# A change to a kernel

A Trainium2 kernel in Tile. Each change is traced through the code before it is run; then its result is given, and at the end why.

## The inputs

From the reference program:

~~~python
D_MODEL = 1024
BATCH = 1
SEQ = 512
DEPTH = 2
GRID_W = 64
NA_HEADS = 8
NA_HEAD_DIM = 64
NA_WIDTH = NA_HEADS * NA_HEAD_DIM
NA_ROWS = 8
NA_COLS = 16
Q_BLOCK_COLS = 16
KEY_BAND_COLS = Q_BLOCK_COLS + NA_COLS
N_COL_BLOCKS = GRID_W // Q_BLOCK_COLS
F_GROUPS = 4
F_GROUP_DIM = 128
F_WIDTH = F_GROUPS * F_GROUP_DIM
IN_COLS = 3 * NA_WIDTH + F_WIDTH + 2 * D_MODEL
D_FF = 2816
RMS_EPS = 1e-6
kernel_name = "hybrid_na_fnet_macaron_encoder"
_drawn_inputs = setup_inputs
def setup_inputs(seed: int = 0) -> dict:
    key = jax.random.key(seed)
    ks = jax.random.split(key, 20)
    L, D, F = DEPTH, D_MODEL, D_FF
    def w(k, shape, fan_in, mult=1.0):
        return jax.random.normal(k, shape, jnp.float32) * (mult * fan_in ** -0.5)
    def gain(k, shape):
        return 1.0 + 0.05 * jax.random.normal(k, shape, jnp.float32)
    return {
        "x": jax.random.normal(ks[0], (BATCH, SEQ, D), jnp.float32),
        "ffn1_norm": gain(ks[1], (L, D)),
        "ffn1_w_in": w(ks[2], (L, D, 2 * F), D),
        "ffn1_w_out": w(ks[3], (L, F, D), F),
        "mix_norm": gain(ks[4], (L, D)),
        "mix_w_in": w(ks[5], (L, D, IN_COLS), D),
        "mix_gate_bias": 0.1 * jax.random.normal(ks[6], (L, 2, D), jnp.float32),
        "na_rpb": 0.5 * jax.random.normal(ks[7], (L, NA_HEADS, 2 * NA_ROWS - 1, 2 * NA_COLS - 1), jnp.float32),
        "na_w_out": w(ks[8], (L, NA_WIDTH, D), NA_WIDTH),
        "f_w_out": w(ks[9], (L, F_WIDTH, D), F_WIDTH),
        "mix_w_o": w(ks[10], (L, D, D), D),
        "ffn2_norm": gain(ks[11], (L, D)),
        "ffn2_w_in": w(ks[12], (L, D, 2 * F), D),
        "ffn2_w_out": w(ks[13], (L, F, D), F),
        "final_norm": gain(ks[14], (D,)),
    }
def setup_inputs(seed=0):
    import zlib
    import numpy as np
    out = dict(_drawn_inputs(seed))
    spreads = {}
    factors = {'mix_gate_bias': 2.792}
    for name, (base, spread) in spreads.items():
        noise = np.random.default_rng([zlib.crc32(name.encode()), seed]).standard_normal(out[name].shape)
        drawn = base * np.exp(spread * noise) if base else spread * noise
        out[name] = __import__('jax').numpy.asarray(drawn.astype(out[name].dtype))
    for name, factor in factors.items():
        out[name] = (out[name] * factor).astype(out[name].dtype)
    return out
~~~

## The kernel

This version passes the check below. Parts that the changes do not touch are left out, as marked.

~~~python
from contextlib import ExitStack, nullcontext
import numpy as np
import concourse.bass as bass
import concourse.tile as tile
from concourse import mybir
from concourse._compat import with_exitstack
F32 = mybir.dt.float32
F32R = mybir.dt.float32r
BF16 = mybir.dt.bfloat16
I32 = mybir.dt.int32
AF = mybir.ActivationFunctionType
ALU = mybir.AluOpType
AX = mybir.AxisListType
P = 128
D = 1024
T = 512
L = 2
DT = D // P
TB = T // P
FF = 2816
FT = FF // P
ROWS, GW, CB = 8, 64, 8
NH, DH = 8, 64
EPS = 1e-6
NEG = -1.0e30
WARM = 9
AHEAD = 2
ORDER = (1, 5, 2, 6, 7, 3, 4)
FETCH = 8
BAND = (0, 1, 3, 4)
NB = 5
CHUNK = (((0, 1, 10), (2, 3, 4, 5), (6, 7, 8, 9)), ((11, 12, 13), (14, 15, 16, 17), (18, 19, 20, 21)))
PLACE = {f: (h, c, i) for h in range(2) for c in range(3) for i, f in enumerate(CHUNK[h][c])}
def _granules():
    names, at = [], {}
    def put(*key):
        at[key] = len(names)
        names.append(key)
# ... lines 39 to 73 left out
GRAN, GRAN_AT = _granules()
# ... lines 75 to 77 left out
):
    nc = tc.nc
    V, S, G, PE = nc.vector, nc.scalar, nc.gpsimd, nc.tensor
    cp = ctx.enter_context(tc.tile_pool(name="cp", bufs=1))
    sp = ctx.enter_context(tc.tile_pool(name="sp", bufs=1))
    np_ = ctx.enter_context(tc.tile_pool(name="np", bufs=1))
    wp = ctx.enter_context(tc.tile_pool(name="wp", bufs=1))
    kp = ctx.enter_context(tc.tile_pool(name="kp", bufs=1))
    pp = ctx.enter_context(tc.tile_pool(name="pp", bufs=8, space=bass.MemoryType.PSUM))
    dp = ctx.enter_context(tc.tile_pool(name="dp", bufs=2, space=bass.MemoryType.DRAM))
    uid = [0]
    def nm(s):
        uid[0] += 1
        return f"{s}_{uid[0]}"
    def slot(dt=F32, s="k", shape=(4, 256)):
        return kp.tile([P, *shape], dt, tag="k", name=nm(s), bufs=23)
    def hilo(s):
        t = slot(F32R, s, (2, T))
        return t[:, 0, :], t[:, 1, :]
    def bank(s="ps"):
        return pp.tile([P, T], F32, tag="ps", name=nm(s))
    def pair(s="ps"):
        return [bank(s), bank(s)]
    x = cp.tile([P, TB, D], F32, tag="x", name="x")
    gn = cp.tile([P, 6 * DT], F32, tag="gn", name="gn")
    idents = cp.tile([P, 2, P], F32, tag="ident", name="ident")
    ident, mirror = idents[:, 0, :], idents[:, 1, :]
    ones = cp.tile([P, 1], F32, tag="ones", name="ones")
# ... lines 106 to 110 left out
    for _ in range(WARM):
        PE.matmul(pw, warm[:, 0:P], warm, start=True, stop=True)
    class Raw:
        def __init__(self, key, n=1024, plus=None):
            self.key, self.n, self.plus, self.t = key, n, plus, None
        def load(self, parts=1):
            if self.t is None:
                self.t = raw_pool[0](self.n)
                for c in range(0, self.n, self.n // parts):
                    cs = slice(c, c + self.n // parts)
                    nc.sync.dma_start(out=self.t[:, cs], in_=wst[GRAN_AT[self.key]][:, cs])
                if self.plus:
                    G.dma_start(out=self.t, in_=wst[GRAN_AT[self.plus]][:, 0 : self.n], accum_op=ALU.add)
    class Item:
        def __init__(self, raw, add=None, neg=False, stage=0, parts=1, pieces=1, then=None):
            self.raw, self.add, self.neg, self.stage, self.parts = raw, add, neg, stage, parts
            self.pieces, self.then = pieces, then
        def load(self):
            self.raw.load(self.pieces)
            if self.add:
                self.add.load()
        def summed(self):
            if self.add:
                V.tensor_tensor(self.raw.t, self.raw.t, self.add.t, ALU.add)
                self.add = None
        def prep(self, nxt):
            n = self.raw.n
            hi = wp.tile([P, 1024], F32R, tag="whi", name=nm("whi"), bufs=3)[:, 0:n]
            lo = wp.tile([P, 1024], F32R, tag="wlo", name=nm("wlo"), bufs=3)[:, 0:n]
            t = self.raw.t
            self.summed()
            if self.neg:
                S.activation(hi, t, AF.Copy, scale=-1.0)
                self.last = V.scalar_tensor_tensor(lo, t, -1.0, hi.bitcast(F32), ALU.mult, ALU.subtract)
            else:
                for c in range(0, n, n // self.parts):
                    cs = slice(c, c + n // self.parts)
                    S.activation(hi[:, cs], t[:, cs], AF.Copy)
                    if nxt:
                        nxt.summed()
                    self.last = V.tensor_tensor(lo[:, cs], t[:, cs], hi[:, cs].bitcast(F32), ALU.subtract)
            if self.then:
                G.dma_start(out=t, in_=wst[GRAN_AT[self.then]][:, 0:n], accum_op=ALU.add)
            self.out = (hi, lo)
    def stage_items():
        items, st = [], 0
        def add(*a, **k):
            items.append(Item(*a, stage=st, **k))
        def strassen(s, name, idx, sizes, order, dma=False, behind=None):
            def key(q, g):
                return (s, name(q), idx, g) if g < 2 else (s, "h" + q, idx, 0)
            r = {}
            for q, q2 in (("a", None), ("b", None), ("c", "a"), ("d", "c")):
                r[q] = [Raw(key(q, g), n, q2 and key(q2, g)) for g, n in enumerate(sizes)]
            d2 = [Raw(key("d", g), n) for g, n in enumerate(sizes)]
            for m in order:
                for g in range(len(sizes)):
                    a, b, c, d = [r[q][g] for q in "abcd"]
                    if m == 1:
                        add(a, neg=True)
                    elif m == 2:
                        add(b)
                    elif m == 3:
                        add(d, None if dma else b)
                    elif m == 4:
                        add(d2[g])
                    elif m == 5:
                        add(d)
                    elif m == 6:
                        add(d, a, then=b.key if dma else None)
                    else:
                        add(c)
                for key in (behind or {}).get(m, ()):
                    add(Raw(key))
        def out_sizes(c):
            return (1024, 512) if c == 0 else (1024, 1024)
        def ffn(s):
            first = not items
            if first:
                for g in range(4):
                    add(Raw((s, "cl", g)), parts=2 if g < 2 else 1, pieces=2 if g == 0 else 1)
            for j in range(NB):
                order = (1, 2, 5, 6, 7, 3, 4) if first and j == 0 else (1, 5, 6, 2, 7, 3, 4)
                strassen(s, lambda q: q, j, (1024,) * (2 if first or j else 3), order)
            for order in ((1,), (2,), (5, 6, 7, 3), (4,)):
                for c in range(3):
                    strassen(s, lambda q: "o" + q, c, out_sizes(c), order)
        for l in range(L):
            ffn((l, 1))
            st += 1
            s = (l, 0)
            two = (1024, 1024)
            qk = [(s, "qk", g) for g in range(8)]
            strassen(s, lambda q: "u" + q, 0, two, (1, 5, 6, 2, 7, 3, 4), behind={5: qk[0:1], 6: qk[1:2], 2: qk[2:3]})
            for key in qk[3:] + [(s, "f", g) for g in range(4)]:
                add(Raw(key))
            st += 1
            for g in range(2):
                add(Raw((s, "n", 0, g)))
            for i in range(2):
                strassen(s, lambda q: "g" + q, i, two, ORDER, True)
            for g in range(2):
                add(Raw((s, "n", 1, g)))
            strassen(s, lambda q: "w" + q, 0, two, ORDER, True)
            ffn((l, 2))
        return items
    class Stream:
        def __init__(self):
            self.items = stage_items()
            self.pos = self.loaded = self.prepped = 0
            self.stage = 0
        def fetch(self, to):
            n = len(self.items)
            while self.loaded < min(to, n) and self.items[self.loaded].stage <= self.stage:
                self.items[self.loaded].load()
                self.loaded += 1
        def prep(self, to):
            n = len(self.items)
            while self.prepped < min(to, n) and self.items[self.prepped].stage <= self.stage:
                self.fetch(self.prepped + FETCH)
                ahead = self.items[self.prepped + 1 : min(self.prepped + 2, self.loaded)]
                self.items[self.prepped].prep(ahead[0] if ahead else None)
                self.prepped += 1
        def enter(self, stage):
            self.stage = stage
            self.fetch(self.prepped + FETCH)
        def finish_stage(self):
            self.prep(len(self.items))
        def next(self, ahead=AHEAD):
            self.prep(self.pos + 1 + ahead)
            it = self.items[self.pos]
            self.pos += 1
            return it.out
    ws = Stream()
    raw_pool = [None]
    def mm3(ps, lh, ll, rh, rl, start, stop, again=False):
        PE.matmul(ps, lh, rh, start=start, stop=False, skip_group_check=again)
        PE.matmul(ps, lh, rl, start=False, stop=False, skip_group_check=again)
        PE.matmul(ps, ll, rh, start=False, stop=stop, skip_group_check=again)
    def split(hi, lo, src, scale=None):
        if scale is None:
            S.activation(hi, src, AF.Copy)
            V.tensor_tensor(lo, src, hi.bitcast(F32), ALU.subtract)
            return
        S.activation(hi, src, AF.Copy, scale=scale)
        V.scalar_tensor_tensor(lo, src, scale, hi.bitcast(F32), ALU.mult, ALU.subtract)
    def small(s, n=8):
        return sp.tile([P, 8], F32, tag=s, name=nm(s), bufs=2)[:, 0:n]
    def rsqrt(ms, n):
        r, t = small("r", n), small("rt", n)
        V.tensor_single_scalar(t.bitcast(I32), ms.bitcast(I32), 1, ALU.logical_shift_right)
        V.tensor_scalar(r.bitcast(I32), t.bitcast(I32), -1.0, float(0x5F3759DF), ALU.mult, ALU.add)
        for _ in range(3):
            V.tensor_tensor(t, r, r, ALU.mult)
            V.scalar_tensor_tensor(t, t, -0.5, ms, ALU.mult, ALU.mult)
            V.scalar_tensor_tensor(r, t, 1.5, r, ALU.add, ALU.mult)
        return r
    class Norm:
        def __init__(self, idx):
            self.idx = idx
            self.mix = idx % 3 == 1
            self.ssq = small("ssq")
            self.inv = {}
            self.raw = {}
            self.due = []
            self.h = [None, None]
            self.l = [None, None]
        def squares(self, i, j, bs=(0, 1)):
            for tb in [2 * j + b for b in bs]:
                junk = sp.tile([P, T], BF16, tag="junk", name=nm("junk"), bufs=2)
                k = 4 * i + tb
                S.activation(junk, x[:, tb, i * T : (i + 1) * T], AF.Square, accum_out=self.ssq[:, k : k + 1])
        def tiles(self, i):
            if self.h[i] is None:
                self.h[i] = np_.tile([P, 4, T], F32R, tag="xh", name=nm("xh"), bufs=2)
                self.l[i] = np_.tile([P, 4, T], F32R, tag="xl", name=nm("xl"), bufs=2)
        def given(self, i, k, src):
            self.tiles(i)
            g = self.gain(4 * i + k)
            split(self.h[i][:, k, :], self.l[i][:, k, :], src, g)
            for j in range(2):
                if (i, j) not in self.raw:
                    self.raw[i, j] = slot(F32, "xr")
                V.tensor_scalar(self.raw[i, j][:, k, :], src[:, j * 256 : (j + 1) * 256], g, None, ALU.mult)
        def later(self, *quads):
            self.due += quads
        def settle(self):
            while self.due:
                self.quad(*self.due.pop(0))
        def quad(self, i, j):
            self.tiles(i)
            js = slice(j * 256, (j + 1) * 256)
            hq, lq = self.h[i][:, :, js], self.l[i][:, :, js]
            raw = self.raw[i, j] = slot(F32, "xr")
            for k2 in range(2):
                tr = bank("tr").rearrange("p (a b) -> p a b", a=2)
                for k in range(2):
                    d = (4 * i + 2 * k2 + k) * P
                    for b in range(2):
                        PE.transpose(tr[:, k, b * P : (b + 1) * P], x[:, 2 * j + b, d : d + P], ident)
                for k in range(2):
                    kt = 2 * k2 + k
                    S.activation(raw[:, kt, :], tr[:, k, :], AF.Copy, scale=self.gain(4 * i + kt))
            split(hq, lq, raw)
        def gain(self, kt):
            c = self.idx * DT + kt
            return gn[:, c : c + 1]
        def terms(self, tb):
            e, f = small("e", 1), small("ef", 1)
            V.tensor_scalar(e, self.ssq[:, tb : tb + 1], 1.0 / D, EPS, ALU.mult, ALU.add)
            V.tensor_scalar(f, e, -0.5, None, ALU.mult)
            return e, f
        def inverse(self, tb, e, f):
            b = self.ssq[:, 4 + tb : 5 + tb]
            q, mh, r, t = small("sq", 1), small("mh", 1), small("inv", 1), small("rt", 1)
            self.inv[tb] = r
            S.activation(q, b, AF.Sqrt, scale=1.0 / D, bias=e)
            yield
            V.tensor_scalar(mh, b, -0.5 / D, f, ALU.mult, ALU.add)
            V.reciprocal(r, q)
            yield
            V.tensor_scalar(t, r, r, mh, ALU.mult, ALU.mult)
            V.tensor_scalar(r, t, 1.5, r, ALU.add, ALU.mult)
            yield
        def inverses(self, a):
            ms, q, r, t = small("ms", 2), small("sq", 2), small("r", 2), small("rt", 2)
            for b in range(2):
                self.inv[a + b] = r[:, b : b + 1]
            V.tensor_tensor(ms, self.ssq[:, a : a + 2], self.ssq[:, 4 + a : 6 + a], ALU.add)
            yield
            V.tensor_scalar(ms, ms, 1.0 / D, EPS, ALU.mult, ALU.add)
            S.activation(q, ms, AF.Sqrt)
            yield
            V.reciprocal(r, q)
            yield
            V.tensor_tensor(t, r, r, ALU.mult)
            yield
            V.scalar_tensor_tensor(t, t, -0.5, ms, ALU.mult, ALU.mult)
            yield
            V.scalar_tensor_tensor(r, t, 1.5, r, ALU.add, ALU.mult)
            yield
        def rstd(self):
            ms = small("ms", 4)
            with tc.high_priority():
                V.tensor_tensor(ms, self.ssq[:, 0:4], self.ssq[:, 4:8], ALU.add)
                V.tensor_scalar(ms, ms, 1.0 / D, EPS, ALU.mult, ALU.add)
                self.r = rsqrt(ms, 4)
            if self.mix:
                pc = bank()
                PE.matmul(pc[:, 0:2], mirror, self.r[:, 3:1:-1], start=True, stop=True)
                self.rflip = small("rflip", 2)
                V.tensor_copy(self.rflip, pc[:, 0:2])
                return
            self.rh, self.r2 = small("rh", 4), small("r2", 4)
            V.tensor_single_scalar(self.rh, self.r, 0.5, ALU.mult)
            V.tensor_tensor(self.r2, self.r, self.r, ALU.mult)
        def spread(self, R):
            row = dp.tile([T], F32, tag="row", name=nm("row"))
            dst = bass.AP(tensor=row.tensor, offset=row.offset, ap=[[1, P], [P, 4]])
            G.dma_start(out=dst, in_=self.r)
            src = bass.AP(tensor=row.tensor, offset=row.offset, ap=[[0, P], [1, T]])
            G.dma_start(out=R, in_=src)
    def late_low(parts, again=False):
        for ps, lh, ll, rh, _, start, _ in parts:
            PE.matmul(ps, lh, rh, start=start, stop=False, skip_group_check=again)
            PE.matmul(ps, ll, rh, start=False, stop=False, skip_group_check=again)
        for ps, lh, _, _, rl, _, stop in parts:
            PE.matmul(ps, lh, rl, start=False, stop=stop, skip_group_check=again)
    def product(ps, acts, kts, start, stop=True, again=False, hook=None, by_block=False, ahead=AHEAD):
        h, l, off = acts
        n = (len(kts) + 1) // 2
        def granule(i, w, b):
            res = []
            for k, kt in enumerate(kts[2 * i : 2 * i + 2]):
                c, z = slice(off + b * P, off + (b + 1) * P), slice(k * T, (k + 1) * T)
                res.append((
                    ps[b], h[:, kt, c], l[:, kt, c], w[0][:, z], w[1][:, z], start and i + k == 0,
                    stop and 2 * i + k == len(kts) - 1,
                ))
            return res
        if by_block:
            w = [ws.next() for _ in range(n)]
            for b in range(2):
                for i in range(n):
                    late_low(granule(i, w[i], b), again)
            return
        for i in range(n):
            w = ws.next(AHEAD if i < n - 1 else ahead)
            if i < n - 1:
                late_low(granule(i, w, 0) + granule(i, w, 1), again)
            else:
                late_low(granule(i, w, 0), again)
                late_low(granule(i, w, 1), again)
            if hook and i == 0:
                hook()
# ... lines 406 to 420 left out
    def combo(dst, in0, in1, op, s):
        V.tensor_tensor(dst, in0, in1, op)
        return parts(dst, s)
    def parts(src, s):
        h, l = slot(F32R, s + "h"), slot(F32R, s + "l")
        split(h, l, src)
        return h, l, 0
    K4 = list(range(4))
    def snap(ps):
        t = slot(F32, "sn", (2, T))
        for b in range(2):
            S.activation(t[:, b, :], ps[b], AF.Copy)
        return t
    def less(ps, t):
        for b in range(2):
            res = V.tensor_tensor(t[:, b, :], ps[b], t[:, b, :], ALU.subtract)
        return res
    def combos(norm, t4):
        norm.tiles(0)
        norm.tiles(1)
        raw, hx, lx = norm.raw, norm.h, norm.l
        acts = {1: (hx[0], lx[0], 0), 2: (hx[1], lx[1], 0), 3: (hx[1], lx[1], 256)}
        if t4:
            acts[4] = (*t4, 0)
        def combine(m):
            if m == 5:
                V.tensor_tensor(raw[0, 0], raw[0, 0], raw[0, 1], ALU.subtract)
                acts[5] = parts(raw[0, 0], "t1")
            elif m == 7:
                V.tensor_tensor(raw[0, 1], raw[0, 1], raw[1, 1], ALU.subtract)
                acts[7] = parts(raw[0, 1], "t3")
            elif m == 6:
                V.tensor_tensor(raw[0, 0], raw[1, 1], raw[0, 0], ALU.add)
                acts[6] = parts(raw[0, 0], "t2")
            else:
                V.tensor_tensor(raw[1, 0], raw[1, 0], raw[0, 0], ALU.subtract)
                if t4:
                    split(*t4, raw[1, 0])
                else:
                    acts[4] = parts(raw[1, 0], "t4")
        return acts, combine
    def stage_ffn(norm, nxt, late):
        hx, lx = norm.h, norm.l
        at = {}
        def at_tile(h, j, c):
            if (h, j, c) not in at:
                at[h, j, c] = slot(F32, "at")
            return at[h, j, c]
        def to_at(a, j, f0, n):
            for q in range(0, n, 2):
                tr = bank("tr").rearrange("p (a b) -> p a b", a=2)
                for k in range(2):
                    for b in range(2):
                        PE.transpose(tr[:, k, b * P : (b + 1) * P], a[:, b, (q + k) * P : (q + k + 1) * P], ident)
                places = [PLACE[f0 + q + k] for k in range(2)]
                h, c, i = places[0]
                if places[1] == (h, c, i + 1):
                    S.activation(at_tile(h, j, c)[:, i : i + 2, :], tr, AF.Copy)
                else:
                    for k, (h, c, i) in enumerate(places):
                        S.activation(at_tile(h, j, c)[:, i, :], tr[:, k, :], AF.Copy)
        raw = norm.raw
        first = norm.idx == 0
        t4 = (hx[0][:, :, 256:512], lx[0][:, :, 256:512])
        pcl = [pair("cl"), pair("cl")] if first else None
        def plain(kt, w, kk, js):
            wh, wl = w
            c = slice(kk * T, (kk + 1) * T)
            i, k = divmod(kt, 4)
            parts = []
            for j in js:
                for b in range(2):
                    t = slice((2 * j + b) * P, (2 * j + b + 1) * P)
                    parts.append((pcl[j][b], hx[i][:, k, t], lx[i][:, k, t], wh[:, c], wl[:, c], kt == 0, kt == DT - 1))
            late_low(parts)
        acts, combine = combos(norm, t4)
        if first:
            for g in range(2):
                w = ws.next()
                for kk in range(2):
                    plain(2 * g + kk, w, kk, (0, 1))
            w2 = [ws.next(), ws.next()]
            for js in ((1,), (0,)):
                for g in range(2):
                    for kk in range(2):
                        plain(4 + 2 * g + kk, w2[g], kk, js)
            with tc.manual_schedule(engines={mybir.EngineType.DVE, mybir.EngineType.Activation}):
                b11, b12, b21, b22 = raw[0, 0], raw[0, 1], raw[1, 0], raw[1, 1]
                V.tensor_tensor(b11, b11, b12, ALU.subtract)
                V.tensor_tensor(b12, b12, b22, ALU.subtract)
                acts[5] = parts(b11, "t1")
                norm.squares(0, 0)
                norm.squares(1, 0)
                V.tensor_tensor(b22, b22, b11, ALU.add)
                acts[7] = parts(b12, "t3")
                V.tensor_tensor(b21, b21, b22, ALU.subtract)
                acts[6] = parts(b22, "t2")
                ws.prep(ws.pos + 3)
# ... lines 519 to 522 left out
        def plain_out():
            for j in range(2):
                th = slot(F32, "th", (2, 256))
                for b in range(2):
                    c = 2 * j + b
                    S.activation(th[:, b, :], pcl[j][b][:, 0:256], AF.Tanh, scale=norm.rh[:, c : c + 1])
                for b in range(2):
                    c = 2 * j + b
                    g, u = pcl[j][b][:, 0:256], pcl[j][b][:, 256:512]
                    V.scalar_tensor_tensor(th[:, b, :], th[:, b, :], 1.0, g, ALU.add, ALU.mult)
                    V.scalar_tensor_tensor(th[:, b, :], u, norm.r2[:, c : c + 1], th[:, b, :], ALU.mult, ALU.mult)
                late_at.append((th, j, 0, 2))
        def settle_at():
            while late_at:
                to_at(*late_at.pop(0))
        def gate(g, j):
            th = slot(F32, "th", (2, T))
            for b in range(2):
                c = 2 * j + b
                S.activation(th[:, b, :], g[:, b, :], AF.Tanh, scale=norm.rh[:, c : c + 1])
            V.scalar_tensor_tensor(th, th, 1.0, g, ALU.add, ALU.mult)
            return th
        def times(z, u, j):
            for b in range(2):
                c = 2 * j + b
                V.scalar_tensor_tensor(z[:, b, :], u[b], norm.r2[:, c : c + 1], z[:, b, :], ALU.mult, ALU.mult)
        def part(h, j, c):
            return at[h, j, c][:, 0 : len(CHUNK[0][c]), :]
        def hl(src, c, s):
            n = len(CHUNK[0][c])
            h, l = slot(F32R, s + "h"), slot(F32R, s + "l")
            split(h[:, 0:n, :], l[:, 0:n, :], src)
            return h, l, 0
        def comb(dst, in0, in1, op):
            V.tensor_tensor(dst, in0, in1, op)
            return dst
        def update(ps, i, j, sign, bs=(0, 1)):
            for b in bs:
                v = x[:, 2 * j + b, i * T : (i + 1) * T]
                V.scalar_tensor_tensor(v, ps[b], 0.25 * sign, v, ALU.mult, ALU.add)
# ... lines 563 to 575 left out
        def make(i):
            if i < len(steps) and i not in made:
                m, c, f = steps[i]
                made[i] = hl(f(), c, f"c{m}")
        def two(settle):
            pa = pair("A")
            product(pa, acts[1], K4, True)
            s1 = snap(pa)
            if settle:
                settle_at()
            pb = pair("B")
            product(pb, acts[5], K4, True)
            return pa, pb, s1, snap(pb)
        def second(s1):
            pc = pair("C")
            product(pc, acts[2], K4, True)
            less(pc, s1)
        def half_gate(g, j):
            r = R[:, j * 256 : (j + 1) * 256].unsqueeze(1).to_broadcast([P, 2, 256])
            th = slot(F32, "th", (2, 256))
            V.tensor_tensor(g, g, r, ALU.mult)
            S.activation(th, g, AF.Tanh, scale=0.5)
            V.scalar_tensor_tensor(g, th, 1.0, g, ALU.add, ALU.mult)
            return r
        def half_times(g, r, u, to, j):
            V.tensor_tensor(to, u, r, ALU.mult)
            V.tensor_tensor(at_tile(0, j, 0)[:, 0:2, :], g, to, ALU.mult)
        def first_block():
            f0 = 2
            def snap_T(ps):
                t = slot(F32, "sn", (2, 256))
                S.activation(t, ps.rearrange("p (m t) -> p m t", m=2), AF.Copy)
                return t
            def less_T(ps, t):
                V.tensor_tensor(t, ps.rearrange("p (m t) -> p m t", m=2), t, ALU.subtract)
# ... lines 611 to 658 left out
        if not first:
            R = slot(F32, "R", (2, T))[:, 0, :]
# ... lines 661 to 701 left out
        ps = {}
        for i, (m, c, _) in enumerate(steps):
# ... lines 704 to 791 left out
    def half(tb, i=None):
        c = slice(0, D) if i is None else slice(i * T, (i + 1) * T)
        return ob[tb][:, c], x[:, tb, c], gf[0][:, c], out[:, tb, c]
    def gained(tb, i):
        if tb not in ob:
            ob[tb] = slot(F32, "o", (D,))
        o_, v, g, _ = half(tb, i)
        V.tensor_tensor(o_, v, g, ALU.mult)
    def scaled(norm, tb):
        o_, _, _, to = half(tb)
        S.activation(o_, o_, AF.Copy, scale=norm.inv[tb])
        nc.sync.dma_start(out=to, in_=o_)
    def whole(norm, tb, i):
        if tb not in ob:
            ob[tb] = slot(F32, "o", (D,))
        o_, v, g, to = half(tb, i)
        V.scalar_tensor_tensor(o_, v, norm.inv[tb], g, ALU.mult, ALU.mult)
        nc.sync.dma_start(out=to, in_=o_)
    def stage_mixer(l, norm, nxt):
        mp = mix_pool[0]
        mir = mp.tile([P, P], F32R, tag="mir", name=nm("mir"), bufs=1)
        def tmp(dt=F32, s="x"):
            return mp.tile([P, T], dt, tag="tmp", name=nm(s), bufs=8)
        ch = mp.tile([P, 2, 2, P], F32R, tag="ch", name=nm("ch"), bufs=1)
        R = mp.tile([P, T], F32, tag="R", name=nm("R"), bufs=1)
# ... lines 817 to 819 left out
        dfs, rots = [], []
        def constants():
            for _ in range(2):
                dfs.append(hilo("dft"))
            rt = slot(F32, "rot", (2, T))
            for hl in range(2):
                for c in range(2):
                    tc.keep_in_program_order(G.dma_start(out=dfs[c][hl], in_=dft[hl, c]))
                src = bass.AP(tensor=rot.tensor, offset=rot.offset + hl * T, ap=[[0, P], [1, T]])
                rots.append(rt[:, hl, :])
                tc.keep_in_program_order(G.dma_start(out=rots[hl], in_=src))
        def proj_T(scale):
            ps = bank()
            wh, wl = ws.next()
            for kt in range(DT):
                c = slice(kt * P, (kt + 1) * P)
                mm3(ps, wh[:, c], wl[:, c], *xs[kt], kt == 0, kt == DT - 1)
            def out():
                t = tmp(s="q")
                V.tensor_tensor(t, ps, R, ALU.mult)
                hi, lo = hilo("q")
                split(hi, lo, t, scale)
                return hi, lo
            return out
        def proj_UV():
            acts, combine = combos(norm, None)
            pa = pair("A")
            product(pa, acts[1], K4, True)
            combine(5)
            s1 = snap(pa)
            pb = pair("B")
            product(pb, acts[5], K4, True)
            norm.settle()
            norm.rstd()
            norm.spread(R)
            combine(6)
            sb = snap(pb)
            q0 = proj_T(DH**-0.5)
            product(pa, acts[6], K4, False, again=True)
            s2 = snap(pa)
            combine(7)
            k0 = proj_T(None)
            pc = pair("C")
            product(pc, acts[2], K4, True)
            with tc.issue_after(less(pc, s1).ins):
                q[0] = q0()
            q1 = proj_T(DH**-0.5)
            combine(4)
            with tc.issue_after(ws.items[ws.prepped - 1].last.ins):
                k[0] = k0()
            product(pa, acts[7], K4, False, again=True)
            less(pa, sb)
            q[1] = q1()
            constants()
            product(pb, acts[3], K4, False, again=True)
            less(pb, s2)
            uh, ul = slot(F32R, "uh", (2, T)), slot(F32R, "ul", (2, T))
            split(uh, ul, s2)
            vt = [None] * 4
            def v_out(c, src):
                t = vt[c] = slot(F32R, "v", (2, T))
                split(t[:, 0, :], t[:, 1, :], src, norm.r[:, c : c + 1])
            for b in range(2):
                v_out(2 + b, sb[:, b, :])
            product(pa, acts[4], K4, False, again=True)
            us = []
            S.activation(mir, mirror, AF.Copy)
            for c in range(2):
                pm = bank()
                PE.matmul(pm, mir, uh[:, 1 - c, :], start=True, stop=False)
                PE.matmul(pm, mir, ul[:, 1 - c, :], start=False, stop=True)
                t = tmp(s="uf")
                S.activation(t, pm, AF.Copy, scale=norm.rflip[:, c : c + 1])
                both = []
                for op in (ALU.add, ALU.subtract):
                    w = tmp(s="ue")
                    V.scalar_tensor_tensor(w, s1[:, c, :], norm.r[:, c : c + 1], t, ALU.mult, op)
                    hi, lo = hilo("u")
                    split(hi, lo, w)
                    both.append((hi, lo))
                us.append(both)
            for b in range(2):
                v_out(b, pa[b])
            return us, vt
# ... lines 904 to 921 left out
        def four_ch(g):
            bh, bl = bt[g]
            p1, p2 = bank(), bank()
            mm3(p1[:, 0:258], ch[:, 0, 0, :], ch[:, 0, 1, :], bh[:, 0:258], bl[:, 0:258], True, True)
            mm3(p2[:, 0:256], ch[:, 1, 0, :], ch[:, 1, 1, :], bh[:, 256:512], bl[:, 256:512], True, True)
            qs = tmp(s="fq")
            V.memset(qs[:, 0:1], 0.0)
            S.activation(qs[:, 1:256], p2[:, 1:256], AF.Copy)
            y = tmp(s="fy")
            V.tensor_tensor(y[:, 0:256], p1[:, 0:256], qs[:, 0:256], ALU.subtract)
            V.tensor_copy(y[:, 256:257], p1[:, 256:257])
            V.tensor_tensor(y[:, 511:256:-1], p1[:, 1:256], qs[:, 1:256], ALU.add)
            hi, lo = hilo("y")
            yv = y.rearrange("p (r b c) -> p b r c", r=8, b=8)
            hv = hi.rearrange("p (b r c) -> p b r c", b=8, r=8)
            S.activation(hv, yv, AF.Copy)
            V.tensor_tensor(lo.rearrange("p (b r c) -> p b r c", b=8, r=8), yv, hv.bitcast(F32), ALU.subtract)
            yf.append((hi, lo))
        o, q, k, bms = [], {}, {}, {}
        def proj_q(hp):
            q[hp] = proj_T(DH**-0.5)()
        def proj_k(hp):
            k[hp] = proj_T(None)()
        def bias_for(hp):
            bms[hp] = []
            for e in range(2):
                res = mp.tile([P, 3, 256], F32, tag="bm", name=nm("bm"), bufs=4)
                nc.sync.dma_start(out=res, in_=bias_in[(l * NH + 2 * hp + e)])
                bms[hp].append(res)
        def att_scores(i):
            hp, pr = divmod(i, 2)
            (qh, ql), (kh, kl) = q[hp], k[hp]
            ps = [bank(), bank()]
            for jj in range(2):
                j = 2 * pr + jj
                ks = slice(BAND[j] * 64, BAND[j] * 64 + 256)
                qs = slice(j * P, (j + 1) * P)
                for i, (a, b) in enumerate(((qh, kh), (qh, kl), (ql, kh))):
                    for e in range(2):
                        r = slice(64 * e, 64 * e + 64)
                        PE.matmul(
                            ps[e][:, jj * 256 : (jj + 1) * 256], a[r, qs], b[r, ks], start=i == 0, stop=i == 2
                        )
            return ps
        def att_probs(i, ps):
            hp, pr = divmod(i, 2)
            s_ = [tmp(s="s"), tmp(s="s")]
            nmx = sp.tile([P, 4], F32, tag="nmx", name=nm("nmx"), bufs=4)
            sm = sp.tile([P, 4], F32, tag="sm", name=nm("sm"), bufs=4)
            rs = sp.tile([P, 4], F32, tag="rs", name=nm("rs"), bufs=4)
# ... lines 972 to 1019 left out
        sc, pt_ = {}, {}
        def att_outs(hp):
            o.append(hilo("o"))
            for i in (2 * hp, 2 * hp + 1):
                att_out(i, pt_.pop(i))
        def att_next(hp):
            if hp:
                for i in (2 * hp - 2, 2 * hp - 1):
                    pt_[i] = att_trans(sc.pop(i))
            if hp < 4:
                ps = [att_scores(i) for i in (2 * hp, 2 * hp + 1)]
                for i, p in zip((2 * hp, 2 * hp + 1), ps):
                    sc[i] = att_probs(i, p)
        def rows_of(src, tb, w):
            ps = bank()
            t = slice(tb * P, (tb + 1) * P)
            for kt, (h_, l_) in enumerate(src):
                wh, wl = w[kt // 2]
                c = slice((kt % 2) * T, (kt % 2 + 1) * T)
                mm3(ps, h_[:, t], l_[:, t], wh[:, c], wl[:, c], kt == 0, kt == 3)
            return ps
        fs, ns = {}, {}
        def fill(src, to, i, w=None):
            w = w or [ws.next(), ws.next()]
            for tb in range(TB):
                if tb % 2 == 0:
                    to[i, tb // 2] = slot(F32, "fs", (2, T))
                ps = rows_of(src, tb, w)
                S.activation(to[i, tb // 2][:, tb % 2, :], ps, AF.Copy)
                yield
        def gate_block(i, bias, acts, after):
            r = norm.r
            def arg(src, which, j):
                t = src if src is not None else slot(F32, "ga", (2, T))
                for b in range(2):
                    c = 2 * j + b
                    V.scalar_tensor_tensor(
                        t[:, b, :], pa[b] if src is None else t[:, b, :], r[:, c : c + 1],
                        bias[which][:, i * T : (i + 1) * T], ALU.mult, ALU.add,
                    )
                S.activation(t, t, AF.Tanh, scale=0.5)
                return t
            def gated(t, y):
                V.scalar_tensor_tensor(y, t, 1.0, y, ALU.add, ALU.mult)
            done = []
            def both(j):
                if j in done and (i, j) in ns:
                    V.tensor_tensor(fs[i, j], fs[i, j], ns[i, j], ALU.add)
                done.append(j)
            def with_f(t, j):
                gated(t, fs[i, j])
                both(j)
            def with_n(t, j):
                if (i, j) in ns:
                    gated(t, ns[i, j])
                    both(j)
                else:
                    ga[j] = t
# ... lines 1078 to 1110 left out
        def merge(i, ga, w, j):
            for b in range(2):
                ps = rows_of(o, 2 * j + b, w)
                g = ga[j][:, b, :]
                V.scalar_tensor_tensor(g, g, 1.0, ps, ALU.add, ALU.mult)
            V.tensor_tensor(ga[j], ga[j], fs[i, j], ALU.add)
        mq = {}
        def to_channels(i, ga, j):
            mq[i, j] = slot(F32, "mq")
            for q in range(2):
                tr = bank("tr").rearrange("p (a b) -> p a b", a=2)
                for k in range(2):
                    for b in range(2):
                        d = (2 * q + k) * P
                        PE.transpose(tr[:, k, b * P : (b + 1) * P], ga[j][:, b, d : d + P], ident)
                S.activation(mq[i, j][:, 2 * q : 2 * q + 2, :], tr, AF.Copy)
# ... lines 1127 to 1135 left out
        def f_rows():
            for i in range(2):
                yield from fill(yf, fs, i)
        f_fill = f_rows()
        def f_some(n):
            for _ in range(n):
                next(f_fill)
# ... lines 1143 to 1162 left out
        B = {(i, j): [z[i].bitcast(F32)[:, :, j * 256 : (j + 1) * 256] for z in (hx, lx)] for i in range(2) for j in range(2)}
        def minus(p, q, s):
            t = [slot(F32, s), slot(F32, s)]
            for z in range(2):
                V.tensor_tensor(t[z], p[z], q[z], ALU.subtract)
                yield t
            V.tensor_tensor(t[0], t[0], t[1], ALU.add)
            yield t
# ... lines 1171 to 1181 left out
        t12, _ = next(first)
# ... lines 1183 to 1189 left out
        acts = {1: (hx[0], lx[0], 0), 2: (hx[1], lx[1], 0), 3: (hx[1], lx[1], 256), 4: (hx[0], lx[0], 256)}
        def high(src, s):
            h = slot(F32R, s + "h")
            S.activation(h, src, AF.Copy)
            return h
        def low(h, src, s):
            l_ = slot(F32R, s + "l")
            V.tensor_tensor(l_, src, h.bitcast(F32), ALU.subtract)
            return h, l_, 0
        with tc.manual_schedule(engines={mybir.EngineType.DVE, mybir.EngineType.Activation}):
# ... lines 1200 to 1210 left out
        for _ in fill(o, ns, 0, w):
            pass
        def behind_weights():
            return tc.issue_after(ws.items[ws.prepped - 1].last.ins)
        def third_parts():
            with behind_weights():
                t3, _ = next(third)
                h3 = high(t3, "t3")
                acts[7] = low(h3, t3, "t3")
        def fourth():
            with behind_weights():
                V.tensor_tensor(t12, B[1, 0][0], t12, ALU.subtract)
                V.tensor_tensor(t12, t12, B[1, 0][1], ALU.add)
                split(hx[0][:, :, 256:512], lx[0][:, :, 256:512], t12)
# ... lines 1225 to 1232 left out
        pa = pair("wA")
        product(pa, a1, K4, True, hook=lambda: to_channels(1, ga1, 1))
# ... lines 1235 to 1240 left out
        pb = pair("wB")
# ... lines 1242 to 1246 left out
        pc = pair("wC")
        product(pc, a2, K4, True)
        with tc.manual_schedule(engines={mybir.EngineType.PE}):
# ... lines 1250 to 1263 left out
        product(pa, a4, K4, False, again=True, hook=lambda: nxt.quad(0, 1))
# ... lines 1265 to 1267 left out
    def put(ps, i, j, sign, bs=(0, 1)):
        for b in bs:
            v = x[:, 2 * j + b, i * T : (i + 1) * T]
            V.scalar_tensor_tensor(v, ps[b], 0.5 * sign, v, ALU.mult, ALU.add)
    scope = [None]
    mix_pool = [None]
    def ffn_raw(n):
        return scope_pool[0].tile([P, 1024], F32, tag="raw", name=nm("raw"), bufs=9)[:, 0:n]
    def mix_raw(n):
        return slot(F32, "raw", (1024,))
    scope_pool = [None]
    def swap_pools(kind, fetch=True):
# ... lines 1280 to 1283 left out
        scope_pool[0] = scope[0].enter_context(tc.tile_pool(name=name, bufs=1, reuse_waits="tile"))
# ... lines 1285 to 1291 left out
    S.dma_start(out=gn, in_=gains)
    swap_pools(0, False)
    norm = Norm(0)
    with tc.manual_schedule(engines={mybir.EngineType.SP}):
# ... lines 1296 to 1309 left out
        norm, nxt = nxt, Norm(3 * l + 2)
        stage_mixer(l, norm, nxt)
        norm, nxt = nxt, Norm(3 * l + 3)
        stage_ffn(norm, nxt, l == L - 1)
        norm = nxt
    scope[0].close()
def _units(w):
    k, m = w.shape
    return w.reshape(k // P, P, m // P, P).transpose(2, 0, 1, 3)
def _qk_granules(w_in):
    a = _units(w_in[:, 0:1024]).reshape(2, 4, DT, P, P).transpose(1, 0, 2, 3, 4).reshape(8, DT, P, P)
    return a.transpose(0, 2, 1, 3).reshape(8, P, DT * P)
def _wide(w, kts, c0):
    return np.concatenate([w[k * P : (k + 1) * P, c0 : c0 + T] for k in kts], axis=1)
# ... lines 1324 to 1352 left out
        _, v, u, ga, gf = np.split(wi, [1024, 1536, 2048, 3072], axis=1)
        for i, z in enumerate(_qk_granules(wi)):
            wst[GRAN_AT[s, "qk", i]] = z
        def four(name, i, w1, c1, w2, c2):
            for z in range(2):
                k1, k2 = (2 * z, 2 * z + 1), (4 + 2 * z, 5 + 2 * z)
                for q, m, c, k in (("a", w1, c1, k1), ("b", w1, c1, k2), ("c", w2, c2, k1), ("d", w2, c2, k2)):
                    wst[GRAN_AT[s, name + q, i, z]] = _wide(m, k, c)
# ... lines 1361 to 1369 left out
def _round12(a):
    b = np.ascontiguousarray(a, np.float32).view(np.uint32).astype(np.uint64)
    b = (b + 0x7FF + ((b >> 12) & 1)) & ~np.uint64(0xFFF)
    return b.astype(np.uint32).view(np.float32)
# ... lines 1374 to 1386 left out
def _constants():
# ... lines 1388 to 1395 left out
    rot = np.stack([np.tile(np.cos(phi), 2), np.tile(np.sin(phi), 2)]).astype(np.float32)
    full = cols.astype(np.float32)
    hi = _round12(full)
# ... lines 1399 to 1404 left out
def kernel(**inputs):
# ... lines 1406 to 1424 left out
    args = [nc.dram_tensor(k, v.shape, F32, kind="ExternalInput").ap() for k, v in arrays.items()]
    o = nc.dram_tensor("out_0_dram", (P, TB, D), F32, kind="ExternalOutput").ap()
# ... lines 1427 to 1433 left out
~~~

## The check

Each version is built for the chip and then run in the instruction-level simulator with its race detector on. The run must end, and the outputs must be finite and agree with the reference within bounds. A version can fail by a data race, a semaphore race, a deadlock, NaN or inf, wrong values, a read of memory that it has not written, or a refusal by the build. The simulator fills memory that was never written with NaN and refuses most reads of bytes that still belong to an earlier tile. Tile gives a tile its slot at its first write; tiles of one tag take their slots in the order in which the code first writes them, while other ready work may be reordered; a deadlock over slots is found when the kernel is built. The race detector takes semaphore waits and drains, with what follows from them, as order. Queue order serves between TensorE's matmuls and transposes, except in the row-tile case below; on another engine it does not order a compute instruction's write after an earlier compute instruction's read, whatever the distance. It also counts as data races, when nothing orders them, two engines on one PSUM bank and 32-partition quadrant, reads included; two matmuls from different row tiles of one tiling mode into one bank and quadrant; and two Pool instructions in which different Q7 cores both read or both write the same 16 partitions, the cores being counted from each operand's start partition. A wait on an engine's compute instruction covers its earlier compute instructions. Most reads of SBUF or PSUM bytes last written under another tensor's name are refused, padding included.

## Change 1, to the kernel above

~~~diff
--- before.py
+++ after.py
@@ -201,7 +201,7 @@
             s = (l, 0)
             two = (1024, 1024)
             qk = [(s, "qk", g) for g in range(8)]
-            strassen(s, lambda q: "u" + q, 0, two, (1, 5, 6, 2, 7, 3, 4), behind={5: qk[0:1], 6: qk[1:2], 2: qk[2:3]})
+            strassen(s, lambda q: "u" + q, 0, two, (1, 5, 6, 2, 7, 3, 4), True, behind={5: qk[0:1], 6: qk[1:2], 2: qk[2:3]})
             for key in qk[3:] + [(s, "f", g) for g in range(4)]:
                 add(Raw(key))
             st += 1
@@ -219,6 +219,7 @@
             self.items = stage_items()
             self.pos = self.loaded = self.prepped = 0
             self.stage = 0
+            self.depth = FETCH
         def fetch(self, to):
             n = len(self.items)
             while self.loaded < min(to, n) and self.items[self.loaded].stage <= self.stage:
@@ -227,13 +228,13 @@
         def prep(self, to):
             n = len(self.items)
             while self.prepped < min(to, n) and self.items[self.prepped].stage <= self.stage:
-                self.fetch(self.prepped + FETCH)
+                self.fetch(self.prepped + self.depth)
                 ahead = self.items[self.prepped + 1 : min(self.prepped + 2, self.loaded)]
                 self.items[self.prepped].prep(ahead[0] if ahead else None)
                 self.prepped += 1
         def enter(self, stage):
             self.stage = stage
-            self.fetch(self.prepped + FETCH)
+            self.fetch(self.prepped + self.depth)
         def finish_stage(self):
             self.prep(len(self.items))
         def next(self, ahead=AHEAD):
@@ -298,6 +299,8 @@
             while self.due:
                 self.quad(*self.due.pop(0))
         def quad(self, i, j):
+            self.quad_high(i, j)()
+        def quad_high(self, i, j):
             self.tiles(i)
             js = slice(j * 256, (j + 1) * 256)
             hq, lq = self.h[i][:, :, js], self.l[i][:, :, js]
@@ -311,7 +314,8 @@
                 for k in range(2):
                     kt = 2 * k2 + k
                     S.activation(raw[:, kt, :], tr[:, k, :], AF.Copy, scale=self.gain(4 * i + kt))
-            split(hq, lq, raw)
+            S.activation(hq, raw, AF.Copy)
+            return lambda: V.tensor_tensor(lq, raw, hq.bitcast(F32), ALU.subtract)
         def gain(self, kt):
             c = self.idx * DT + kt
             return gn[:, c : c + 1]
@@ -356,14 +360,15 @@
                 V.tensor_scalar(ms, ms, 1.0 / D, EPS, ALU.mult, ALU.add)
                 self.r = rsqrt(ms, 4)
             if self.mix:
-                pc = bank()
-                PE.matmul(pc[:, 0:2], mirror, self.r[:, 3:1:-1], start=True, stop=True)
-                self.rflip = small("rflip", 2)
-                V.tensor_copy(self.rflip, pc[:, 0:2])
                 return
             self.rh, self.r2 = small("rh", 4), small("r2", 4)
             V.tensor_single_scalar(self.rh, self.r, 0.5, ALU.mult)
             V.tensor_tensor(self.r2, self.r, self.r, ALU.mult)
+        def flip(self):
+            pc = bank()
+            PE.matmul(pc[:, 0:2], mirror, self.r[:, 3:1:-1], start=True, stop=True)
+            self.rflip = small("rflip", 2)
+            V.tensor_copy(self.rflip, pc[:, 0:2])
         def spread(self, R):
             row = dp.tile([T], F32, tag="row", name=nm("row"))
             dst = bass.AP(tensor=row.tensor, offset=row.offset, ap=[[1, P], [P, 4]])
@@ -443,21 +448,20 @@
         if t4:
             acts[4] = (*t4, 0)
         def combine(m):
-            if m == 5:
-                V.tensor_tensor(raw[0, 0], raw[0, 0], raw[0, 1], ALU.subtract)
-                acts[5] = parts(raw[0, 0], "t1")
-            elif m == 7:
-                V.tensor_tensor(raw[0, 1], raw[0, 1], raw[1, 1], ALU.subtract)
-                acts[7] = parts(raw[0, 1], "t3")
-            elif m == 6:
-                V.tensor_tensor(raw[0, 0], raw[1, 1], raw[0, 0], ALU.add)
-                acts[6] = parts(raw[0, 0], "t2")
-            else:
-                V.tensor_tensor(raw[1, 0], raw[1, 0], raw[0, 0], ALU.subtract)
-                if t4:
-                    split(*t4, raw[1, 0])
-                else:
-                    acts[4] = parts(raw[1, 0], "t4")
+            p, a, b, op = {
+                5: ((0, 0), (0, 0), (0, 1), ALU.subtract),
+                7: ((0, 1), (0, 1), (1, 1), ALU.subtract),
+                6: ((0, 0), (1, 1), (0, 0), ALU.add),
+                4: ((1, 0), (1, 0), (0, 0), ALU.subtract),
+            }[m]
+            V.tensor_tensor(raw[p], raw[a], raw[b], op)
+            if m != 4 or not t4:
+                acts[m] = (slot(F32R, f"t{m}h"), slot(F32R, f"t{m}l"), 0)
+            h, l, _ = acts[m]
+            S.activation(h, raw[p], AF.Copy)
+            yield
+            V.tensor_tensor(l, raw[p], h.bitcast(F32), ALU.subtract)
+            yield
         return acts, combine
     def stage_ffn(norm, nxt, late):
         hx, lx = norm.h, norm.l
@@ -493,7 +497,10 @@
                     t = slice((2 * j + b) * P, (2 * j + b + 1) * P)
                     parts.append((pcl[j][b], hx[i][:, k, t], lx[i][:, k, t], wh[:, c], wl[:, c], kt == 0, kt == DT - 1))
             late_low(parts)
-        acts, combine = combos(norm, t4)
+        acts, steps_of = combos(norm, t4)
+        def combine(m):
+            for _ in steps_of(m):
+                pass
         if first:
             for g in range(2):
                 w = ws.next()
@@ -838,40 +845,66 @@
                 t = tmp(s="q")
                 V.tensor_tensor(t, ps, R, ALU.mult)
                 hi, lo = hilo("q")
-                split(hi, lo, t, scale)
-                return hi, lo
+                if scale is None:
+                    S.activation(hi, t, AF.Copy)
+                else:
+                    S.activation(hi, t, AF.Copy, scale=scale)
+                def rest():
+                    if scale is None:
+                        V.tensor_tensor(lo, t, hi.bitcast(F32), ALU.subtract)
+                    else:
+                        V.scalar_tensor_tensor(lo, t, scale, hi.bitcast(F32), ALU.mult, ALU.subtract)
+                    return hi, lo
+                return rest
             return out
         def proj_UV():
             acts, combine = combos(norm, None)
-            pa = pair("A")
-            product(pa, acts[1], K4, True)
-            combine(5)
-            s1 = snap(pa)
-            pb = pair("B")
-            product(pb, acts[5], K4, True)
-            norm.settle()
-            norm.rstd()
-            norm.spread(R)
-            combine(6)
-            sb = snap(pb)
-            q0 = proj_T(DH**-0.5)
-            product(pa, acts[6], K4, False, again=True)
-            s2 = snap(pa)
-            combine(7)
-            k0 = proj_T(None)
-            pc = pair("C")
-            product(pc, acts[2], K4, True)
-            with tc.issue_after(less(pc, s1).ins):
+            ws.depth = 7
+            with tc.manual_schedule(engines={mybir.EngineType.DVE, mybir.EngineType.Activation}):
+                t = {5: combine(5)}
+                def step(m):
+                    if m not in t:
+                        t[m] = combine(m)
+                    next(t[m])
+                def t1():
+                    step(5)
+                    step(5)
+                pa = pair("A")
+                product(pa, acts[1], K4, True, hook=t1)
+                norm.rstd()
+                norm.spread(R)
+                ws.prep(ws.pos + 3)
+                low10 = norm.quad_high(*norm.due.pop(0))
+                s1 = snap(pa)
+                step(6)
+                pb = pair("B")
+                product(pb, acts[5], K4, True, hook=low10)
+                sb = snap(pb)
+                step(6)
+                q0 = proj_T(DH**-0.5)
+                step(7)
+                step(7)
+                product(pa, acts[6], K4, False, again=True)
+                s2 = snap(pa)
+                k0 = proj_T(None)
+                step(4)
+                q0 = q0()
+                step(4)
+                pc = pair("C")
+                product(pc, acts[2], K4, True)
                 q[0] = q0()
-            q1 = proj_T(DH**-0.5)
-            combine(4)
-            with tc.issue_after(ws.items[ws.prepped - 1].last.ins):
+                q1 = proj_T(DH**-0.5)
+                norm.flip()
+                k0 = k0()
+                less(pc, s1)
                 k[0] = k0()
-            product(pa, acts[7], K4, False, again=True)
-            less(pa, sb)
-            q[1] = q1()
-            constants()
-            product(pb, acts[3], K4, False, again=True)
+                product(pa, acts[7], K4, False, again=True)
+                q1 = q1()
+                constants()
+                less(pa, sb)
+                q[1] = q1()
+                product(pb, acts[3], K4, False, again=True)
+            ws.depth = FETCH
             less(pb, s2)
             uh, ul = slot(F32R, "uh", (2, T)), slot(F32R, "ul", (2, T))
             split(uh, ul, s2)
@@ -939,9 +972,9 @@
             yf.append((hi, lo))
         o, q, k, bms = [], {}, {}, {}
         def proj_q(hp):
-            q[hp] = proj_T(DH**-0.5)()
+            q[hp] = proj_T(DH**-0.5)()()
         def proj_k(hp):
-            k[hp] = proj_T(None)()
+            k[hp] = proj_T(None)()()
         def bias_for(hp):
             bms[hp] = []
             for e in range(2):
~~~

### Trace

1. Hunks in order.
- `strassen(... "u" ...)` gains `dma=True`: item m=6 gets `then=b.key`, and item m=3 loses `add=b`.
- Stream gets `self.depth` in place of FETCH; it is 7 inside proj_UV and FETCH (8) afterwards.
- `quad` becomes `quad_high` (transposes, ACT copies, ACT high part) plus a returned DVE low part.
- `rstd` drops the mirror matmul, which becomes `flip()`: one PSUM tile of tag "ps" and `rflip`.
- `combine` becomes a two-step generator using "k" slots; stage_ffn wraps it in a draining loop.
- `proj_T` now has three phases: matmuls; then `V.tensor_tensor(t, ps, R)` and the ACT high part; then the DVE low part.
- proj_UV is reordered, with DVE and Activation under `tc.manual_schedule`.
- `proj_q` and `proj_k` call one level more.

2. Does `dma=True` keep the weight sum right? The order is (1, 5, 6, 2, 7, 3, 4). At m=6, `add(d, a, then=b.key)` gives d+a, is split, and then `G.dma_start(out=t, in_=wst[GRAN_AT[self.then]]..., accum_op=ALU.add)` adds b from DRAM. At m=3, `add(d, None)` splits d+a+b. Before the change m=3 added `b.t` to d+a, and item 2 had not altered b. The sum is the same. b's key is `(s, "ub", 0, g)`, the key its own Raw loads. The accumulate is issued from GpSimd, which the Trainium skill's DMA page requires for accumulation. Tile orders it after the split that reads t and before the next read of t.

3. Is the new `combine` algebra the old one? m=5: raw00 = raw00 - raw01. m=7: raw01 = raw01 - raw11. m=6: raw00 = raw11 + raw00. m=4: raw10 = raw10 - raw00. The table holds exactly these. With t4 given, `acts[4]` already exists, so `if m != 4 or not t4` leaves it alone and the write goes to the t4 views, as before. In stage_ffn, `for _ in steps_of(m)` runs both halves.

4. Are the generator steps complete before each use in proj_UV? The hook `t1` steps 5 twice before `product(pb, acts[5])`. Step 6 runs once before pb and once after `snap(pb)`, both before `product(pa, acts[6])`. Step 7 runs twice, before `product(pa, acts[7])`. Step 4 runs twice, around `q0 = q0()`, before `acts[4]`. m=6 overwrites raw[0,0] only after t1's low part has read it, and m=4 reads raw[1,0] after `quad_high` has filled it.

5. Does one pop of `norm.due` cover `settle()`? Only one entry is popped, and the name low10 fits quad (1, 0). The lines that call `later` are left out, so the number of entries is not settled here. If the entry is (1, 0), the hook low10 writes the low part inside product(pb), before `acts[2]` is read by product(pc).

6. Call depth of proj_T. q0: `proj_T(...)`, `q0 = q0()` gives `rest`, `q[0] = q0()` gives (hi, lo). k0 and q1 go the same way. `proj_q` uses `()()`. `rest` writes `lo` before returning it. R is written by `norm.spread(R)` earlier in the program.

7. PSUM slots. `pp` has `bufs=8`, all under tag "ps", and first writes take slots in code order. In proj_UV:
- pa: 2 banks, live until the last `v_out(b, pa[b])`.
- tr: 2 banks in `quad_high`, released by the ACT copies that follow.
- pb: 2 banks, live until `less(pb, s2)`. Total 4.
- q0: total 5.
- k0: `k0 = proj_T(None)` writes its bank at the call. Total 6.
- `q0 = q0()` runs `V.tensor_tensor(t, ps, R)`, the last reader of q0's bank. Total 5.
- pc: `product(pc, acts[2], K4, True)` takes 2. Total 7.
- `q[0] = q0()` touches no PSUM.
- `q1 = proj_T(DH**-0.5)` takes 1. Total 8, so the pool is full.
Next comes `norm.flip()`, with `pc = bank()` and a matmul into it: a ninth tile.

8. Who can release a slot for flip? pa is written again by acts[7] and acts[4], and pb by acts[3]. k0's bank ends with the `V.tensor_tensor` inside `k0 = k0()`. pc's banks end with `less(pc, s1)`. q1's bank ends with `q1 = q1()`. In program order the text is:
`q1 = proj_T(DH**-0.5)` / `norm.flip()` / `k0 = k0()` / `less(pc, s1)`.
All the earliest releases are therefore DVE instructions written after flip.

9. Can those DVE instructions go ahead of flip? flip ends with `V.tensor_copy(self.rflip, pc[:, 0:2])`, a DVE instruction, and the block stands under `tc.manual_schedule(engines={DVE, Activation})`, which fixes DVE to the written order. The copy needs the mirror matmul, the matmul needs a slot, and the slot needs k0's tensor_tensor, which stands behind the copy on DVE. That is a cycle. Could an earlier tile be free after all? q0's slot has already been counted as returned and tr's two as well. Without them the live set is still pa 2, pb 2, k0 1, pc 2, q1 1, which is 8.

10. Did the old order avoid this? The old mirror matmul sat in `rstd` with only pa and pb live, 4 tiles. The old k0 was evacuated under `issue_after`, with no DVE order forced against the mirror copy. The cycle is new. It does not depend on the left-out lines, since banks from other stages could only raise the count.

11. The remaining places. "k" slots: dropping the hold on b frees raw tiles, and depth 7 lowers demand; the full total rests on left-out lines. `rflip` is written in `flip` before `S.activation(t, pm, ..., scale=norm.rflip...)`. The mirror matmul reads self.r, made by rstd earlier. `less(pc, s1)` comes before the reads of s1 in the u loop. None of these gives an earlier failure.

12. Weighing. The weight sums, combinations and call depths close. The PSUM count at `norm.flip()` does not: eight live banks, and every release lies behind flip's own copy in fixed DVE order. It occurs on every schedule and would be met while slots are given out at build time. The remaining doubt is whether manual_schedule is strict. The forecast is a deadlock over PSUM slots.

Verdict before the run: it deadlocks (chance of passing: 7 in 100).

### Result

The version deadlocked.

~~~text
DeadlockException: Deadlock detected!
Tile bm_760_3891 (needed by I-3892, InstDMACopy from kernel.py::982) is waiting for a slot of tag 'bm' of pool 'stage_526' (bufs=4); all of that tag's slots are held by bm_657_3410, bm_658_3412, bm_706_3649, bm_707_3651.
Tile ps_611_3223 (needed by I-3224, InstMatmult from kernel.py::369) is waiting for a slot of tag 'ps' of pool 'pp' (bufs=8); all of that tag's slots are held by A_552_2910, A_553_2911, B_574_3000, B_575_3001, C_599_3153, C_600_3154, ps_591_3113, ps_607_3192.
If the tiles on a line above must be live at the same time, raise bufs= for their tag or give some of them another tag.
  line 1460, in kernel: with tile.TileContext(nc) as tc:
~~~

## Trying a fix

Steps 7 to 9 found this fault. The waiting ps_611_3223 is flip's bank; the eight holders are A, B and C, two each, ps_591_3113 of k0 and ps_607_3192 of q1. Moving `norm.flip()` behind `less(pc, s1)` puts three releases before its copy. The bm wait is likely downstream.

~~~diff
--- before.py
+++ after.py
@@ -895,7 +895,7 @@
                 q[0] = q0()
                 q1 = proj_T(DH**-0.5)
-                norm.flip()
                 k0 = k0()
                 less(pc, s1)
+                norm.flip()
                 k[0] = k0()
                 product(pa, acts[7], K4, False, again=True)
~~~

At its new place flip meets A 2, B 2 and q1 1, so its bank is the sixth of eight. The DVE releases of k0 and C precede its copy, and `rflip` is still written before the `pm` copies read it. No new tile is added. A second fault could have been hidden, in the bm or k slots or in the single pop of `norm.due`; that risk is moderate to small. Chance of passing: 86 in 100.

The patched version passed the check.

The pass confirms that the placement of `norm.flip()` closed the slot deadlock, in the build and the simulator alone, as the patched version was not run on a chip. The patch cures the fault. It gives up the earlier place of flip's copy on DVE. Directly behind `k0 = k0()` one bank would also be free, a place not tried. Calling the bm wait downstream was a guess over left-out lines; no bm line was changed, and the wait went.

## Why change 1 failed

The deciding rule joins the stated slot rule, that tiles of one tag are first written in code order, to the code's `bufs=8` and manual DVE order. A reader fixed in front of every instruction that could free its own tile's slot closes a cycle. Before the change the mirror matmul sat in `rstd`, outside any manual order in `proj_UV`, when only `pa` and `pb` held banks across it.

On a chip. The build stops while the instructions are being ordered, so no program exists and nothing reaches a chip.

The trace in hindsight. The forecast was right, by the real cause. Steps 7 to 9 decided it and hold.

Step 5 rested on left-out lines for the entries in `norm.due`, and step 11 left the "k" total open. The patched version keeps the single pop, `ws.depth = 7` and the "k" slots as the change made them, and it passed, so neither hid a second fault that the check meets. The doubt in step 12, whether `manual_schedule` is strict, is settled by the failure together with the pass of the patched version, which differs from it only in the order of three lines.

The trace did not foresee the `bm` line. It went with the deadlock over banks, which fits a consequence.

To carry over. When a change moves a matmul that takes a fresh PSUM tile into a block whose DVE order is fixed, count the live tiles of its tag at that point. If the pool is full, check that at least one slot can be released without waiting for an instruction that the fixed order puts behind the new tile's own reader. The release may be written before that reader on the same engine, or come from another engine that does not wait for it.
